# A change to a kernel

A Trainium2 kernel in raw Bass. Each change is traced through the code before it is run; then its result is given, and at the end why.

## The inputs

From the reference program:

~~~python
D_MODEL = 1024
BATCH = 1
SEQ = 512
DEPTH = 1
DEC_BATCH = 8
DEC_SEQ = 1
PAST_LEN = 256
PAGE_SIZE = 128
N_META = 16
MIX_WIDTH = D_MODEL
H_M = 4
D_V_M = MIX_WIDTH // 2 // H_M
D_QK_M = D_V_M // 2
H_DA = 4
D_V_DA = MIX_WIDTH // 2 // H_DA
D_QK_DA = D_V_DA // 2
CHUNK = 128
Q_BLOCK = 128
N_GROUPS = 4
EXPERTS_PER_GROUP = 8
N_EXPERTS = N_GROUPS * EXPERTS_PER_GROUP
TOP_K_IN_GROUP = 2
D_EXPERT = D_MODEL // 4
EPS = 1e-6
FORGET_BIAS = 3.0
PROJ_SIZES = (H_M * D_QK_M, H_M * D_QK_M, H_M * D_V_M, H_M * D_V_M, H_M, H_M,
              H_DA * 2 * D_QK_DA, H_DA * 2 * D_QK_DA, H_DA * D_V_DA)
PROJ_WIDTH = sum(PROJ_SIZES)
kernel_name = 'hymba_mlstm_diffattn_hmoe_step'
~~~

The reference program's inputs, by name, type and shape:

~~~text
x_prompt: float32 [1, 512, 1024]
x_sample: float32 [8, 1, 1024]
cache_k: float32 [1, 20, 128, 4, 128]
cache_v: float32 [1, 20, 128, 4, 128]
state_C: float32 [1, 8, 4, 128, 64]
state_n: float32 [1, 8, 4, 64]
state_m: float32 [1, 8, 4]
page_table: int32 [8, 2]
meta_tokens: float32 [16, 1024]
norm_mix: float32 [1, 1024]
w_in: float32 [1, 1024, 3080]
b_gates: float32 [1, 8]
head_norm_m: float32 [1, 128]
lambda_q1: float32 [1, 64]
lambda_k1: float32 [1, 64]
lambda_q2: float32 [1, 64]
lambda_k2: float32 [1, 64]
head_norm_da: float32 [1, 128]
w_out: float32 [1, 1024, 1024]
norm_ffn: float32 [1, 1024]
w_group: float32 [1, 1024, 4]
b_group: float32 [1, 4]
w_router: float32 [1, 1024, 32]
b_router: float32 [1, 32]
w_gate_e: float32 [1, 32, 1024, 256]
w_up_e: float32 [1, 32, 1024, 256]
w_down_e: float32 [1, 32, 256, 1024]
norm_final: float32 [1024]
~~~

## The kernel

This version passes the check below. Parts that the changes do not touch are left out, as marked.

~~~python
import math
from contextlib import ExitStack
import concourse.bass as bass
from concourse import mybir
D = 1024
SEQ = 512
NMETA = 16
NDEC = 8
PAST = 256
PAGE = 128
NPAGES = PAST // PAGE
NPOOL = 20
H = 4
DQ = 64
DV = 128
NEXP = 32
NGRP = 4
EPG = NEXP // NGRP
DE = 256
KC = D // 128
FC = DE // 128
EPS = 1e-6
LAM_INIT = 0.8 - 0.6 * math.exp(-0.3 * 0)
NT = SEQ // 128
# ... lines 25 to 27 left out
TOK = SEQ + N4
NTILES = NT + 1
SLOTS = 64
PAIRS = NEXP // 2
ASSIGN = 2 * (SEQ + NMETA + NDEC)
XBLOCKS = (ASSIGN - 1) // SLOTS
XPAIRS = (XBLOCKS + 1) // 2 + 1
XBLOCKS = 2 * XPAIRS
XROW = NEXP * SLOTS
DUMP = XROW + XBLOCKS * SLOTS
GROWS = DUMP + 256
SECOND = 1024
assert TOK <= SECOND
NPAIRS = GROWS // 128
NOROW = 1 << 20
NOROOM = 4096
MAXQ = (SEQ + NMETA + NDEC) // SLOTS
STATIC = PAIRS + 1
LASTLY = (T4, 0, 1, 2, 3)
NSETS = 3
EARLY = NSETS
FULL = 10
TURNS = [(n, n) for n in range(FULL + 1)] + [(FULL, PAIRS)] + [(n, n) for n in range(FULL + 1, PAIRS)]
STATIC = len(TURNS)
LAST = {n: i for i, (n, c) in enumerate(TURNS)}
W_COLS = dict(mqk=0, mv=512, mo=1024, gates=1536, dq=1544, dk=2056, dv=2568)
BLOCKS = ["dv", "dq", "dk", "mqk", "mv", "mo", "wo0", "wo1"]
PROJ = BLOCKS[:6]
FEATURE = ("dq", "dk", "mqk")
UNITS = [(j, h) for j in (4, 0, 1, 2, 3) for h in range(H)]
def nrows(j):
    return 128 if j < NT else N4
def col(j):
    return 128 * j
def schedule():
    order = [("xt", 0), ("xt", 1)]
    for m in range(NT):
        order += [("acc", "dv", m)] + ([("xt", m + 2)] if m + 2 < NTILES else [])
    order += [("small", "dv")]
    def block(b):
        items = [("acc", b, m) for m in range(4)] + [("small", b)]
        if b != "dv" and b != "mo":
            items += [("ft", b)]
        if b == "dk":
            items += [("tok", "dk", j) for j in range(NT)]
        if b == "mqk":
            items += [("tok", "mk", j) for j in range(NT)]
        return items
    dk = block("dk")
    order += block("dq") + [("gates",)]
    for m in range(4):
        order += [dk[m], ("decscore", 2 * m), ("decscore", 2 * m + 1)] + ([("rowexp",)] if m == 1 else [])
    order += dk[4:] + [("rows",)]
    mqk, mv, mo = block("mqk"), block("mv"), block("mo")
    back = [("rct",)] + mqk[:1] + [("decsm",)] + mqk[1:] + [("dect",)] + mv[:1] + [("decmix",)] + mv[1:3] + [("decmix2",)]
    back += mv[3:4] + [("decsel",)] + mv[4:] + mo[:2]
    halves = lambda items: [part for i in items for part in ([("pre",) + i[1:], i] if i[0] == "acc" else [i])]
    back = halves(back)
    work = {"pre": 4, "acc": 4, "small": 4, "decmix": 3, "decmix2": 3}
    done, selected = 0, False
    total = sum(work.get(i[0], 1) for i in back)
    whole, normed, prev = [], None, None
    for n, u in enumerate(UNITS):
        if prev:
            order.append(("tp",) + prev)
        order.append(("qk",) + u)
        if normed is not None:
            order.append(("ona", normed))
        while back and (n == len(UNITS) - 1 or done + work.get(back[0][0], 1) / 2 < total * (n + 1) / len(UNITS)):
            done += work.get(back[0][0], 1)
            selected |= back[0][0] == "decsel"
            order.append(back.pop(0))
        if normed is not None:
            order.append(("oa", normed))
            normed = None
        if prev:
            order.append(("pv",) + prev)
            whole += [prev[0]] if prev[1] == H - 1 else []
        if selected and whole and n < len(UNITS) - 1:
            normed = whole.pop(0)
            order.append(("hsa", normed))
        prev = u
    inner = tuple(i[1] for i in order if i[0] == "hsa")
    outer = [j for j in range(NTILES) if j not in inner]
    fill = iter(halves(mo[2:4]) + mo[4:] + [("wa", j, half) for j in range(NT) for half in range(2)] + [("wa", T4, 0)])
    more = lambda: [next(fill)]
    sig = iter([("sig", j, half) for j in range(NTILES) for half in range(2)])
    gate = lambda: [next(sig)]
    norm = lambda kind: [(kind, j) for j in outer]
    order += [("decay", 0)] + more() + [("tp",) + prev, ("mqk_s", 0)] + more() + [("pv",) + prev] + norm("hsa")
    order += [("decay", 1), ("mpa", 0)] + gate() + more() + [("mqk_s", 1)] + norm("ona") + more() + [("mpb", 0), ("decay", 2)]
    order += norm("oa") + gate() + more() + [("mpa", 1)] + gate() + more() + [("mqk_s", 2)] + gate() + more()
    order += [("mpb", 1), ("decay", 3), ("mdec1",)] + more() + [("mpa", 2)] + gate() + more() + [("mqk_s", 3), ("wsk",)] + more()
    order += [("mpb", 2)] + gate() + more() + [("mpa", 3)] + more() + [("mpb", 3)] + more()
    order += [("hs", 0), ("hs", 1)] + gate() + [("on", 0), ("mdec2",)] + more() + [("hs", 2), ("on", 1)] + gate() + [("ot", 0)]
    for j in range(NTILES):
        order += [(k, j + d) for k, d in (("hs", 3), ("on", 2), ("ot", 1)) if j + d < NTILES]
        norm = [("rt", j - 1), ("xn", j - 1)] if j else []
        order += norm + [("wo", j, 0)] if j == T4 else [("wo", j, 0)] + norm
        order += [("wo", j, 1)] if j < T4 else []
        order += gate() if j < 2 else []
        order += [("logit", j - 1)] if j else []
        order += [("mdec3",)] if j == 2 else []
    assert not list(fill) and not list(sig)
    order += [("rt", T4), ("xn", T4), ("logit", T4), ("cfin", 0), ("rank",), ("cfin", 1), ("invert",), ("order",), ("weights",)]
    order += [("cfin", 2)]
    return order
ORDER = schedule()
def small_bank(b):
    return "a0" if b == "mo" else "t"
def last_half(item):
    return item[0] == "wo" and (item[2] == 1 or item[1] == T4)
def banks_of(item):
    kind = item[0]
    if kind == "xt":
        return ("Sa",) if item[1] % 2 == 0 else ("Sb",)
    if kind == "acc":
        return ("a%d" % (item[2] % 2),)
    if kind in ("wo", "wa"):
        return ("a%d" % item[2],)
    if kind == "small":
        return (small_bank(item[1]),)
    if kind == "tp":
        return ("t", "m") if item[1] < NT else ("m",)
    if kind == "tok":
        return ("pt"[item[2] % 2],)
    if kind == "cfin":
        return ("Sa",) if item[1] == 2 else ()
    if kind == "rt":
        return ("Sb" if item[1] < T4 else "Sa",)
    return {"ot": ("Sa",), "gates": ("t", "p"), "ft": ("p",),
            "rct": ("t",), "decsm": ("t",), "dect": ("p",), "decmix": ("t",), "decmix2": ("p",), "decsel": ("t",), "qk": ("Sa", "Sb"), "pv": ("p",),
            "mqk_s": ("Sa", "Sb"), "mpa": ("t",), "mpb": ("p",), "oa": ("t",), "mdec2": ("t",),
            "logit": ("t",), "rank": ("p",), "invert": ("t",)}.get(kind, ())
def fillings():
    count, nth = {}, {}
    for item in ORDER:
        for b in banks_of(item):
            region = b.rstrip("2")
            nth[item, b] = count.get(region, 0)
            count[region] = count.get(region, 0) + 1
    return nth, count
NTH, TOTAL = fillings()
NCONST = 15
NFIN = 5
NSTATE = 3
def counted(match, base=0):
    return {item: base + n + 1 for n, item in enumerate(i for i in ORDER if match(i))}
RSQ = counted(lambda i: i[0] in ("hsa", "hs") or last_half(i), NTILES)
SUMS = counted(lambda i: i[0] in ("hsa", "hs"))
NORMED = counted(lambda i: i[0] in ("ona", "on"))
INNER = [i for i in ORDER[:ORDER.index(("decay", 0))] if i[0] == "hsa"]
OFF = [0, 512, 896, 1152]
def build(nc, x_prompt, x_sample, cache_k, cache_v, state_C, state_n, state_m, page_table, meta_tokens,
# ... lines 182 to 186 left out
    ALU, ACT, AX = mybir.AluOpType, mybir.ActivationFunctionType, mybir.AxisListType
    ctx = ExitStack()
    with ctx:
        def sb(name, shape, dt=f32):
            return ctx.enter_context(nc.sbuf_tensor(name, shape, dt))
        def sem(name):
            return ctx.enter_context(nc.semaphore(name))
        def dram(name, shape):
            return nc.dram_tensor(name, shape, f32, kind="Internal").ap()
# ... lines 196 to 203 left out
        XHT = sb("XHT", [128, 2 * NTILES * D + KC * TOK])
        X = XHT[:, 0:NTILES * D].rearrange("p (j d) -> p j d", d=D)
        HO = XHT[:, NTILES * D:2 * NTILES * D].rearrange("p (j d) -> p j d", d=D)
        hT = XHT[:, 2 * NTILES * D:].rearrange("p (k t) -> p k t", t=TOK)
        WS = sb("WS", [128, 18432])
        FT = sb("FT", [128, 12 * TOK])
        DVt = sb("DVt", [128, NTILES, H * DV])
        MVA = sb("MVA", [128, NTILES, H, DV + 1])
        MO = sb("MO", [128, NTILES, H * DV])
        MK = sb("MK", [128, NTILES, H * DQ])
# ... lines 214 to 226 left out
        RC = sb("RC", [128, NTILES, 68])
# ... lines 228 to 256 left out
        mqkT = FT[:, 8 * TOK:12 * TOK].rearrange("p (m t) -> p m t", t=TOK)
        feat = {"dq": dqT, "dk": dkT, "mqk": mqkT}
        hn = [HO[:, 0, :], HO[:, 1, :]]
        tokst = [HO[:, n // 2, 512 * (n % 2):512 * (n % 2) + 512] for n in range(6)]
        blkslot = [WS[:, 4096 * s:4096 * (s + 1)].rearrange("p (k n) -> p k n", n=512) for s in range(3)]
        SC = WS[:, 12288:18432]
        GB = SC[:, 0:H * TOK].rearrange("p (h t) -> p h t", t=TOK)
        WTs = [(SC[:, o:o + 1280], SC[0:NMETA, o + 1280:o + 1280 + TOK]) for o in (2208, 4040)]
        P2 = [SC[:, o:o + 2 * 528].rearrange("p (m s) -> p m s", m=2) for o in (2208, 4040)]
        AT = SC[:, 5096:5096 + 640].rearrange("p (b t) -> p b t", t=128)
        R = SC[:, 4040:4040 + TOK]
# ... lines 268 to 280 left out
        QB = WS[:, 10240:10240 + 2048].rearrange("p (b d) -> p b d", d=DQ)
        dvflat = DVt[:, :, :].rearrange("p a b -> p (a b)")
        sqd, junk2 = dvflat[:, 0:D], dvflat[:, D:2 * D]
        bank = [ctx.enter_context(nc.psum_tensor("bank%d" % n, [128, 512], f32)) for n in (0, 1)]
        Sps = ctx.enter_context(nc.psum_tensor("scores", [128, 2, 1024], f32))
        pt_, pp_ = (ctx.enter_context(nc.psum_tensor(n, [128, 512], f32)) for n in ("bank_t", "bank_p"))
        PS = {"a0": bank[0], "a1": bank[1], "t": pt_, "p": pp_, "m": Sps[:, 1, 896:1024]}
# ... lines 288 to 300 left out
        act_step, dve_step, pool_step, sp_step = (sem(n) for n in ("act_step", "dve_step", "pool_step", "sp_step"))
# ... lines 302 to 329 left out
        ho_ready = sem("ho_ready")
# ... lines 331 to 351 left out
        XG = [DVt[:, 0:2, :].rearrange("p a b -> p (a b)"), DVt[:, 2:4, :].rearrange("p a b -> p (a b)")]
        mvflat = MVA[:, :, :, :].rearrange("p a b c -> p (a b c)")
        YO = [mvflat[:, 0:D], mvflat[:, D:2 * D]]
        hflat = XHT[:, 2 * NTILES * D:]
        xT = [hflat[:, 2048 + 1024 * s:3072 + 1024 * s].rearrange("p (k t) -> p k t", t=128) for s in range(2)]
        SG = [dvflat[:, 2048 + 256 * s:2304 + 256 * s] for s in range(2)]
        AB = [mvflat[:, 2048 + 256 * s:2304 + 256 * s] for s in range(2)]
# ... lines 359 to 362 left out
        def piece(n):
            at[0] += n
            return moflat[:, at[0] - n:at[0]]
        L = Lt[:, :, :]
# ... lines 367 to 371 left out
        MM = piece(96).bitcast(bf16)
# ... lines 373 to 378 left out
        GONE = piece(NPAIRS)
        unsorted = at[0]
        CX = piece(32 * MAXQ)
# ... lines 382 to 397 left out
        def onehots(space, pairs):
            inp = space[:, 0:640].bitcast(bf16).rearrange("p (n r) -> p n r", r=128)
            hit = space[:, 640:640 + 10 * pairs].rearrange("p (n a) -> p n a", n=10)
            out = space[:, 640 + 10 * pairs:640 + 20 * pairs].bitcast(bf16).rearrange("p (n o a) -> p n o a", n=10, o=2)
            return inp, hit, out
# ... lines 403 to 405 left out
        TE = sb("TE", [1, XBLOCKS + 1], i32)
        TP = nold[0:1, 0, 0:NEXP].bitcast(i32)
        pw = sb("pw", [128, 2, NTILES])
        YG = [WS[:, 2 * D * j:2 * D * (j + 1)].rearrange("p (c d) -> p c d", c=2) for j in range(NTILES)]
        def before(eng, item, b):
            if NTH[item, b]:
                eng.wait_ge(freed[b.rstrip("2")], NTH[item, b])
        def after(eng, item, b):
            eng.wait_ge(filled[b.rstrip("2")], NTH[item, b] + 1)
        def drained(eng, item, b):
            eng.wait_ge(freed[b.rstrip("2")], NTH[item, b] + 1)
        def reuse(eng, done, turns):
            if not (isinstance(turns, int) and turns == 0):
                eng.wait_ge(done, turns)
        def count(kind, *rest):
            n = 0
            for item in ORDER:
                if item[0] == kind:
                    n += 1
                    if item[1:] == rest:
                        return n
        def further_blocks(eng):
            return eng.value_load(TE[0:1, XBLOCKS:XBLOCKS + 1], min_val=0, max_val=XBLOCKS)
        def further(eng, more, pair):
            with eng.If(more > 2):
                with eng.Fori(1, XPAIRS) as i:
                    with eng.If(more > 2 * i):
                        pair(i)
        DEC = [(b, p) for b in range(NDEC) for p in range(NPAGES)]
        UIDX = {u: n for n, u in enumerate(UNITS)}
        block = ctx.enter_context(nc.Block())
        @block.sync
        def _(sp):
            small = [(gffn[:, :], norm_ffn[0].rearrange("(p k) -> p k", k=KC)),
                     (bgi[:, :], b_gates[0, 0:H].rearrange("(h a) -> h a", a=1)),
                     (bgf[:, :], b_gates[0, H:2 * H].rearrange("(h a) -> h a", a=1)),
# ... lines 442 to 448 left out
                     (dr[S0:N4, 0:4], state_m[0])]
            small += [(lamv[:, n, :], v[0].partition_broadcast(128))
                      for n, v in enumerate((lambda_q1, lambda_k1, lambda_q2, lambda_k2))]
            def load_x(j):
                sp.dma_start(X[:, j, :], x_prompt[0, 128 * j:128 * (j + 1), :]).then_inc(x_in[j], 16)
            def load_block(n):
                b = BLOCKS[n]
                if n >= 3:
                    sp.wait_ge(block_used, n - 2)
                src = (w_out[0].rearrange("(k p) n -> p k n", k=KC)[:, :, 512 * int(b[2]):512 * int(b[2]) + 512]
                       if b[:2] == "wo" else
                       w_in[0].rearrange("(p k) n -> p k n", k=KC)[:, :, W_COLS[b]:W_COLS[b] + 512])
                sp.dma_start(blkslot[n % 3], src).then_inc(block_in[n % 3], 16)
            def gate(w, e):
                sp.dma_start(Wgu[w][:, 0], w_gate_e[0, e].rearrange("(p k) n -> p k n", k=KC)).then_inc(gate_in[w // 2], 16)
            def up(w, e):
                sp.dma_start(Wgu[w][:, 1], w_up_e[0, e].rearrange("(p k) n -> p k n", k=KC)).then_inc(up_in[w // 2], 16)
            def down(w, e):
                sp.dma_start(Wdn[w], w_down_e[0, e].rearrange("(p f) n -> p f n", f=FC)).then_inc(dn_in[w // 2], 16)
# ... lines 468 to 476 left out
            sp.wait_ge(dr_zeroed, 1)
            assert len(small) == NCONST
            for dst, src in small:
                sp.dma_start(dst, src, allow_slow_non_contiguous=True).then_inc(const_in, 16)
            load_block(2)
            for item in ORDER:
                kind = item[0]
                if kind == "small" and PROJ.index(item[1]) + 3 < len(BLOCKS):
                    load_block(PROJ.index(item[1]) + 3)
                if kind == "small":
                    drained(sp, item, small_bank(item[1]))
                    if item[1] == "dq":
                        sp.dma_start(dec_q, tokst[0][S0:N4]).then_inc(dq_out, 16)
                        sp.wait_ge(dq_out, 16)
                        for b in range(len(qring)):
                            sp.dma_start(qring[b], dec_q[b].partition_broadcast(128)).then_inc(q_in[b], 16)
                    elif item[1] == "dk":
                        s = tokst[1]
                        sp.dma_start(k_prompt[0, 0, 0:NMETA].rearrange("t h d -> t (h d)"),
# ... lines 496 to 502 left out
                    elif item[1] == "dv":
# ... lines 504 to 508 left out
                        sp.dma_start(v_sample[0, :, 0].rearrange("t h d -> t (h d)"),
                                     DVt[S0:N4, T4, :]).then_inc(v_out, 16)
                    elif item[1] == "mqk":
                        sp.dma_start(dec_mq, MQ4[S0:N4]).then_inc(dm_out, 16)
                        sp.dma_start(dec_mk, MK[S0:N4, T4, :]).then_inc(dm_out, 16)
                elif kind == "decscore" and item[1] + len(qring) < NDEC:
                    b = item[1]
                    sp.wait_ge(page_used, NPAGES * (b + 1))
                    sp.dma_start(qring[b], dec_q[b + len(qring)].partition_broadcast(128)).then_inc(q_in[b], 16)
                elif kind == "tok":
                    name, j = item[1:]
                    if name == "dk":
                        drained(sp, item, "pt"[j % 2])
                        sp.dma_start(k_prompt[0, 0, NMETA + 128 * j:NMETA + 128 * (j + 1)]
                                     .rearrange("t h d -> t (h d)"), tokst[2 + j]).then_inc(tok_out, 16)
                elif kind == "gates":
                    sp.wait_ge(rows_scan, 2)
                    sp.dma_start(g_rows, rG).then_inc(g_out, 16)
                    sp.dma_start(m_prompt[0, 0, :].rearrange("(h a) -> h a", a=1), rM[:, TOK - 1:TOK],
                                 allow_slow_non_contiguous=True).then_inc(m_out, 16)
                elif kind == "rows":
                    sp.wait_ge(g_out, 16)
                    sp.wait_ge(squares, NTILES)
                    sp.dma_start(GB, g_rows.rearrange("h t -> (h t)").partition_broadcast(128)
                                 .rearrange("p (h t) -> p h t", t=TOK)).then_inc(g_in, 16)
                elif kind == "dect":
                    sp.wait_ge(dec_coef, 1)
                    sp.dma_start(dec_ps.rearrange("(r a) -> r a", a=1), Sq[:, PAST:PAST + 1],
# ... lines 537 to 559 left out
                elif last_half(item):
# ... lines 561 to 565 left out
                    if j == 2:
                        drained(sp, ("rt", 1), "Sb")
                        gate(4, 4)
                    elif j == T4:
                        drained(sp, ("rt", 3), "Sb")
                        up(4, 4)
                elif kind == "xn":
# ... lines 573 to 577 left out
                    if j == 3:
                        gate(5, 5)
                        sp.wait_ge(fin_out, 16 * NSTATE)
                        up(3, 3)
                        down(3, 3)
                elif kind == "ot" and item[1] == 0:
                    after(sp, ("mpb", H - 1), "p")
                    after(sp, ("wa", T4, 0), "a0")
                    for load in (gate, up, down):
                        for w in range(2):
                            load(w, w)
            sp.wait_ge(block_used, len(BLOCKS))
            gate(2, 2)
            gate(3, 3)
            up(2, 2)
            down(2, 2)
# ... lines 594 to 609 left out
            def next_gate_up(n):
                ids[n] = [sp.value_load(TP[0:1, 2 * n + u:2 * n + u + 1], min_val=0, max_val=NEXP - 1) for u in range(2)]
                sp.wait_ge(gate_filled, LAST[n - NSETS] + 1)
                for u in range(2):
                    gate(2 * (n % NSETS) + u, ids[n][u])
                sp.wait_ge(gu_filled, LAST[n - NSETS] + 1)
                for u in range(2):
                    up(2 * (n % NSETS) + u, ids[n][u])
            next_gate_up(NSETS)
            for n in range(NSETS, PAIRS):
# ... lines 620 to 622 left out
                for u in range(2):
                    down(2 * (n % NSETS) + u, ids[n][u])
            more = further_blocks(sp)
            sp.wait_ge(dn_filled, LAST[PAIRS - 2] + 1)
            for j in range(NTILES):
                n = nrows(j)
                sp.dma_start(X[0:n, j, :], x_rows[128 * j:128 * j + n]).then_inc(x_back[j], 16)
            def further_pair(i):
                ids = [sp.value_load(TE[0:1, bass.DynSlice(2 * i + u, 1)], min_val=0, max_val=NEXP - 1) for u in range(2)]
                second = more - (2 * i + 1)
                def both(load, signal):
                    load(0, ids[0])
                    with sp.If(second > 0):
                        load(1, ids[1])
                    with sp.If(second < 1):
                        sp.nop().then_inc(signal[0], 16)
                sp.wait_ge(y0, i + (STATIC - 1))
                both(gate, gate_in)
                both(up, up_in)
                both(down, dn_in)
            further(sp, more, further_pair)
            sp.wait_ge(all_out, 1)
            src = out_rows.rearrange("(c t) d -> t c d", c=2)
            for c in range(2):
                sp.dma_start(YG[T4][S0:N4, c], src[SEQ + S0:SEQ + N4, c]).then_inc((x_back, y_in)[c][T4], 16)
            for j in range(NT):
                for c in range(2):
                    sp.dma_start(YG[j][:, c], src[128 * j:128 * (j + 1), c]).then_inc((x_back, y_in)[c][j], 16)
            for n, j in enumerate(LASTLY):
                if j < NT:
                    for half in range(2):
# ... lines 654 to 663 left out
        def _(pool):
            steps = [0]
            def link(ins):
                steps[0] += 1
                ins.then_inc(pool_step, 1)
                pool.wait_ge(pool_step, steps[0])
# ... lines 670 to 678 left out
            def decode_masks():
                for m, o in ((mask1, 0), (mask2, 16)):
                    link(pool.memset(m[:, :], 0.0))
                    for g in range(4):
                        link(pool.affine_select(out=m[:, :], in_=m[:, :], compare_op=ALU.not_equal, fill=1.0,
                                                base=-(36 * g + o), pattern=[[-1, H]], channel_multiplier=1))
                link(pool.memset(sel[:, :], 0.0))
                for g in range(4):
                    for h in range(H):
                        link(pool.affine_select(out=sel[:, S0:N4], in_=sel[:, S0:N4], compare_op=ALU.not_equal, fill=1.0,
                                                base=-(32 * g + h), pattern=[[-H, NDEC]], channel_multiplier=1))
                pool.nop().then_inc(sel_made, 1)
            def rsqrt(dst, src, width, wait_sem, wait_val):
                pool.wait_ge(wait_sem, wait_val)
                link(pool.tensor_scalar(dst, src, 1.0 / width, EPS, ALU.mult, ALU.add))
                n = dst.shape[1]
                pool.tensor_tensor(dst, dst, neghalf[0:dst.shape[0], 0:n], ALU.pow).then_inc(rsq, 1)
                roots[0] += 1
                pool.wait_ge(rsq, roots[0])
# ... lines 698 to 726 left out
            def gather(dst, cache, b, p, signal):
                pool.indirect_dma_start(
                    dst, None, cache[0].rearrange("n t h d -> (n t) (h d)"),
                    bass.IndirectOffsetOnAxis(ap=pages[:, b * NPAGES + p:b * NPAGES + p + 1].bitcast(u32), axis=0))\
                    .then_inc(signal, 16)
            pool.wait_ge(pages_ready, 1)
            for n, (b, p) in enumerate(DEC):
                if n >= 4:
                    pool.wait_ge(page_used, n - 3)
                gather(kring[n % 4], cache_k, b, p, page_in[n % 4])
                if n == 3:
                    decode_masks()
            for n, (b, p) in enumerate(DEC):
                if n < 4:
                    pool.wait_ge(page_used, n + 13)
# ... lines 742 to 747 left out
            for item in ORDER:
                kind = item[0]
                if kind == "decay":
# ... lines 751 to 759 left out
                    pool.wait_ge(decay_masked, h + 1)
                elif kind in ("hsa", "hs"):
                    j = item[1]
                    n = nrows(j)
                    heads = slice(4, 8) if kind == "hsa" else slice(0, 4)
                    rsqrt(rr8[0:n, j, heads], ss8[0:n, j, heads], DV, sums_ready, SUMS[item])
                elif last_half(item):
# ... lines 767 to 771 left out
            def fetch(i):
                s = i % 2
                c = TURNS[i][1]
                if i >= EARLY:
                    pool.wait_ge(ids_ready, 2)
                if i >= 2:
                    pool.wait_ge(xt_filled, i - 1)
                pool.indirect_dma_start(XG[s], None, tok_rows,
                                        bass.IndirectOffsetOnAxis(ap=slot_ids[:, c, 0:1].bitcast(u32), axis=0),
                                        bounds_check=TOK - 1, oob_is_err=False).then_inc(xg_in[s], 16)
            def store(i):
                s = i % 2
                c = TURNS[i][1]
                pool.wait_ge(y0, i + 1)
                pool.wait_ge(y1, i + 1)
                pool.indirect_dma_start(out_rows, bass.IndirectOffsetOnAxis(ap=slot_ids[:, c, 1:2].bitcast(u32), axis=0),
                                        YO[s], None, bounds_check=2 * SECOND - 1, oob_is_err=False).then_inc(y_out[s], 16)
            for i in range(3):
                fetch(i)
# ... lines 791 to 803 left out
            def further_pair(i):
# ... lines 805 to 807 left out
                pool.indirect_dma_start(XG[0], None, tok_rows,
                                        bass.IndirectOffsetOnAxis(ap=row_ids[:, :].bitcast(u32), axis=0),
                                        bounds_check=TOK - 1, oob_is_err=False).then_inc(xg_in[0], 16)
                pool.wait_ge(y0, y_due)
                pool.wait_ge(y1, y_due)
# ... lines 813 to 816 left out
                pool.indirect_dma_start(out_rows, bass.IndirectOffsetOnAxis(ap=out_ids[:, :].bitcast(u32), axis=0),
                                        YO[0], None, bounds_check=2 * SECOND - 1, oob_is_err=False).then_inc(y_out[0], 16)
                pool.wait_ge(y_out[0], out_due)
                pool.reg_add(out_due, out_due, 16)
            more = further_blocks(pool)
            further(pool, more, further_pair)
            pool.nop().then_inc(all_out, 1)
            for k, j in enumerate(LASTLY):
                n = nrows(j)
                rsqrt(rr[0:n, 10 + j:11 + j], ss[0:n, 10 + j:11 + j], D, fsq, k + 1)
        @block.scalar
        def _(act):
            steps = [0]
            def link(ins):
                steps[0] += 1
                ins.then_inc(act_step, 1)
                act.wait_ge(act_step, steps[0])
# ... lines 834 to 846 left out
            def copy(dst, src, scale=1.0):
                return act.activation(dst, src, ACT.Copy, scale=scale)
            for item in ORDER:
                kind = item[0]
                if kind == "gates":
# ... lines 852 to 861 left out
                    act.activation(rE[:, :], rE[:, :], ACT.Ln, bias=1.0).then_inc(rows_ln, 1)
                elif kind == "acc":
                    b, m = item[1:]
                    after(act, item, "a%d" % (m % 2))
                    src = PS["a%d" % (m % 2)]
                    if b in FEATURE:
                        scale = DQ ** -0.5 if b == "dq" or (b == "mqk" and m >= 2) else 1.0
                        ins = copy(feat[b][:, m, 0:512], src[:, :], scale)
                    elif b == "dv":
                        ins = copy(DVt[:, m, :], src[:, :])
                    elif b == "mv":
                        if m == 0:
                            act.wait_ge(page_used, len(DEC))
                        ins = copy(MVA[:, m, :, 0:DV], src[:, :].rearrange("p (h d) -> p h d", d=DV))
                    else:
                        if m == 0:
                            after(act, ("decsel",), "t")
                        ins = act.activation(MO[:, m, :], src[:, :], ACT.Exp, scale=-1.0)
                    ins.then_inc(freed["a%d" % (m % 2)], 1)
                elif kind == "small":
                    b = item[1]
                    r = small_bank(b)
                    after(act, item, r)
                    for u in range(2):
                        src = PS[r][64 * u:64 * u + N4, 0:256]
                        cols = slice(256 * u, 256 * u + 256)
                        if b == "dq":
                            ins = copy(tokst[0][0:N4, cols], src, DQ ** -0.5)
                        elif b == "dk":
                            ins = copy(tokst[1][0:N4, cols], src)
                        elif b == "mqk":
                            ins = copy(MK[0:N4, T4, :], src, DQ ** -0.5) if u else copy(MQ4, src)
                        elif b == "dv":
                            ins = copy(DVt[0:N4, T4, cols], src)
                        elif b == "mv":
                            ins = copy(MVA[0:N4, T4, 2 * u:2 * u + 2, 0:DV], src.rearrange("p (h d) -> p h d", d=DV))
                        else:
                            ins = act.activation(MO[0:N4, T4, cols], src, ACT.Exp, scale=-1.0)
                    ins.then_inc(freed[r], 1)
                elif kind == "ft":
                    b = item[1]
                    after(act, item, "p")
                    src = PS["p"][:, 0:4 * N4].rearrange("p (m t) -> p m t", t=N4)
                    copy(vT4[:, :, :] if b == "mv" else feat[b][:, :, 512:TOK], src).then_inc(freed["p"], 1)
                elif kind == "tok":
                    name, j = item[1:]
                    r = "pt"[j % 2]
                    after(act, item, r)
                    if name == "dk":
                        ins = copy(tokst[2 + j], PS[r][:, :])
                    else:
                        ins = copy(MK[:, j, :], PS[r][:, 0:256])
                    ins.then_inc(freed[r], 1)
                elif kind == "rowexp":
# ... lines 916 to 920 left out
                    act.activation(lam[:, 2:4], lam[:, 0:2], ACT.Exp).then_inc(lam_exp, 1)
                elif kind == "rct":
                    after(act, item, "t")
                    copy(RC[:, 0:NT, :], PS["t"][:, 0:NT * 68].rearrange("p (j r) -> p j r", r=68))
                    copy(RC[0:N4, T4, :], PS["t"][0:N4, NT * 68:NTILES * 68]).then_inc(freed["t"], 1)
                elif kind == "decsm":
                    act.wait_ge(dec_max, 1)
                    act.activation(Sq[:, 0:PAST + 1], Sq[:, 0:PAST + 1], ACT.Exp, bias=dcol[:, 1:2],
                                   accum_out=dcol[:, 2:3]).then_inc(dec_exp, 1)
                elif kind == "qk":
# ... lines 931 to 935 left out
                    P = P2[u % 2]
# ... lines 937 to 977 left out
                elif item == ("cfin", 2):
                    after(act, item, "Sa")
                    copy(cfin, Sps[:, 0, 0:H * DQ].rearrange("p (h d) -> p h d", d=DQ))
                    copy(nfin, Sps[0:1, 0, 256:512]).then_inc(freed["Sa"], 1)
                elif kind in ("hsa", "hs"):
                    j = item[1]
                    n = nrows(j)
                    if SUMS[item] > 1:
                        act.wait_ge(sums_ready, SUMS[item] - 1)
                    if kind == "hsa":
                        drained(act, ("pv", j, H - 1), "p")
                        drained(act, ("decsel",), "t")
                        after(act, ("decmix2",), "p")
                    else:
                        drained(act, ("mpa", H - 1), "t")
# ... lines 993 to 995 left out
                    else:
                        drained(act, ("pv",) + UNITS[-1], "p")
                        act.wait_ge(v_out, 16 * 6)
                        junk_rows = sqd[0:n, 0:512]
                    first = 4 if kind == "hsa" else 0
                    for u in range(4):
                        c = slice(DV * (first + u), DV * (first + u + 1))
# ... lines 1003 to 1029 left out
            def first_half(i):
                s = i % 2
                act.wait_ge(dn_filled, i + 1)
                if i >= 2:
                    act.wait_ge(y_out[s], 16 * (i // 2))
                copy(YO[s][:, 0:512], Sps[:, 0, 0:512]).then_inc(y0, 1)
# ... lines 1036 to 1047 left out
            def further_pair(i):
                act.wait_ge(gu_filled, i + STATIC)
                act.activation(SG[0], PS["p"][:, 0:DE], ACT.Silu).then_inc(silu_done, 1)
                act.wait_ge(at_filled, i + STATIC)
                copy(aT[0], Sps[:, 1, 512:768].rearrange("p (f t) -> p f t", t=128)).then_inc(at_evac, 1)
                act.wait_ge(dn_filled, i + STATIC)
                copy(YO[0][:, 0:512], Sps[:, 0, 0:512]).then_inc(y0, 1)
# ... lines 1055 to 1065 left out
        def _(dve):
            v = nc.vector
            steps = [0]
            def link(ins):
                steps[0] += 1
                ins.then_inc(dve_step, 1)
                dve.wait_ge(dve_step, steps[0])
# ... lines 1073 to 1092 left out
            def tbanks(item):
                if banks_of(item) == ("a0", "a1"):
                    return [("a0", bank[0]), ("a1", bank[1])]
                b = banks_of(item)[0]
                return [(b, Sps[:, b == "Sb", 0:512]), (None, Sps[:, b == "Sb", 512:1024])]
# ... lines 1098 to 1169 left out
            def mask_products(b, m, dst):
                dve.wait_ge(sel_made, 1)
                after(dve, item, b)
                v.tensor_tensor(dst.rearrange("p (h d) -> p h d", d=DV), PS[b][:, :].rearrange("p (h d) -> p h d", d=DV),
                                m[:, :, None].to_broadcast([128, H, DV]), ALU.mult).then_inc(freed[b], 1)
# ... lines 1175 to 1188 left out
            def rows_found(pairs):
                n = pairs.stop - pairs.start
                tile, row = PS["t"][:, 0:n], PS["t"][:, n:2 * n]
                gone = GONE[:, pairs]
                link(v.tensor_scalar(gone, tile, 0.0, float(NOROW), ALU.is_equal, ALU.mult))
                link(v.scalar_tensor_tensor(gone, tile, 128.0, gone, ALU.mult, ALU.add))
                link(v.tensor_tensor(slot_ids[:, pairs, 1], gone, row, ALU.add))
                return v.tensor_scalar(slot_ids[:, pairs, 0], slot_ids[:, pairs, 1], NOROW | SECOND - 1, None, ALU.bitwise_and)
            for item in ORDER:
# ... lines 1198 to 1249 left out
                elif kind == "decscore":
# ... lines 1251 to 1259 left out
                    if b == NDEC - 1:
                        dve.wait_ge(page_used, len(DEC))
                        link(v.memset(MVA[:, :, :, DV:DV + 1], 1.0))
                elif kind == "decsm":
# ... lines 1264 to 1293 left out
                elif kind == "qk":
# ... lines 1295 to 1299 left out
                    P = P2[u % 2]
# ... lines 1301 to 1322 left out
                elif kind in ("mpa", "mpb"):
                    h = item[1]
                    if item == ("mpa", 0):
                        dve.wait_ge(sums_ready, len(INNER))
                    b = "t" if kind == "mpa" else "p"
                    after(dve, item, b)
# ... lines 1329 to 1346 left out
                elif kind in ("ona", "on"):
                    j = item[1]
                    n = nrows(j)
                    att = kind == "ona"
                    dve.wait_ge(rsq, RSQ["hsa" if att else "hs", j])
                    ho = HO[0:n, j, 512:1024] if att else HO[0:n, j, 0:512]
                    hd = ho.rearrange("p (u d) -> p u d", d=DV)
# ... lines 1354 to 1396 left out
                    def first(onehot, vals, best, width, tmp):
                        bw = lambda a: a[:, :, None].to_broadcast([128, NTILES, width])
                        link(v.tensor_tensor(tmp, vals, bw(best), ALU.is_equal))
                        link(v.tensor_tensor(tmp, tmp, kiota[:, None, 0:width].to_broadcast([128, NTILES, width]), ALU.mult))
                        link(v.tensor_reduce(key, tmp, AX.X, ALU.max))
                        link(v.tensor_tensor(onehot, tmp, bw(key), ALU.is_equal))
# ... lines 1403 to 1511 left out
            def late_rows():
                gsum, ex, p1 = c5[1], c5[5], c5[7]
                dve.wait_ge(gexp, 2)
                link(v.tensor_reduce(gsum, Gx, AX.X, ALU.add))
                link(v.tensor_scalar(p1, ex, 1.0, None, ALU.add))
                link(v.tensor_tensor(p1, p1, gsum, ALU.mult))
                link(v.reciprocal(pw[:, 0, :], p1))
                link(v.tensor_tensor(pw[:, 1, :], pw[:, 0, :], ex, ALU.mult))
                dve.wait_ge(late_filled, 1)
                rows_found(slice(EARLY, NPAIRS)).then_inc(ids_ready, 1)
            def rows_in(dst):
                for half in range(2):
                    ins = v.tensor_tensor(dst[:, 4 * half:4 * half + 4, :],
                                          bank[half][:, :].rearrange("p (k t) -> p k t", t=128),
                                          gffn[:, 4 * half:4 * half + 4, None].to_broadcast([128, 4, 128]), ALU.mult)
                return ins
            def rows_of(i):
                s = i % 2
                dve.wait_ge(xt_filled, i + 1)
                if i >= 2:
                    dve.wait_ge(gu_filled, i - 1)
                rows_in(xT[s]).then_inc(xt_evac, 1)
            def second_half(i):
                s = i % 2
                dve.wait_ge(dn_filled, i + 1)
                if i >= 2:
                    dve.wait_ge(y_out[s], 16 * (i // 2))
                v.tensor_copy(YO[s][:, 512:1024], Sps[:, 0, 512:1024]).then_inc(y1, 1)
            def finish(k):
                j = LASTLY[k]
                r = slice(0, 128) if j < NT else slice(S0, N4)
                dve.wait_ge(rsq, 4 * NTILES + k + 1)
                if k == 0:
                    dve.wait_ge(gfin_in, 16)
                for c in ((slice(0, D),) if j == T4 else (slice(0, 512), slice(512, D))):
                    v.scalar_tensor_tensor(X[r, j, c], X[r, j, c], rr[r, 10 + j:11 + j], gfin[r, c],
                                           ALU.mult, ALU.mult).then_inc(yfin, 1)
# ... lines 1549 to 1562 left out
            def further_pair(i):
                dve.wait_ge(xt_filled, i + STATIC)
                rows_in(xT[0]).then_inc(xt_evac, 1)
                dve.wait_ge(silu_done, i + STATIC)
                v.tensor_tensor(AB[0], SG[0], PS["p"][:, DE:2 * DE], ALU.mult).then_inc(act_done, 1)
                dve.wait_ge(dn_filled, i + STATIC)
                v.tensor_copy(YO[0][:, 512:1024], Sps[:, 0, 512:1024]).then_inc(y1, 1)
# ... lines 1570 to 1588 left out
        def _(pe):
            def transpose_rows(rows, item, j):
                n = nrows(j)
                names = banks_of(item)
                for half in range(2):
                    b = names[min(half, len(names) - 1)]
                    if half == 0 or len(names) == 2:
                        before(pe, item, b)
                    dst = bank[half][:, :] if len(names) == 2 else Sps[:, b == "Sb", 512 * half:512 * half + 512]
                    for k in range(4):
                        mm = pe.transpose(dst[:, 128 * k:128 * k + n], rows[0:n, 4 * half + k:D:KC], ident[0:n, 0:n])
                    if len(names) == 2 or half == 1:
                        mm.then_inc(filled[b], 1)
            def find_rows(buffers, pairs):
                in_onehot, _, pair_onehot = buffers
                for n in range(10):
                    mm = pe.matmul(PS["t"][:, 0:2 * pairs], in_onehot[:, n, :],
                                   pair_onehot[:, n].rearrange("p o a -> p (o a)"), start=(n == 0), stop=(n == 9))
                return mm
            def mix_values(dst, rows):
                before(pe, item, dst)
                for b in rows:
# ... lines 1611 to 1621 left out
            for item in ORDER:
# ... lines 1623 to 1706 left out
                elif kind == "decsm":
                    pe.wait_ge(page_used, len(DEC))
                    before(pe, item, "t")
                    for p in range(NPAGES):
# ... lines 1711 to 1750 left out
                elif kind == "tp":
                    j, h = item[1:]
                    n = 128 if j < NT else NMETA
                    P = P2[UIDX[j, h] % 2]
# ... lines 1755 to 1819 left out
                elif kind == "oa":
                    j = item[1]
                    n = nrows(j)
                    pe.wait_ge(ho_ready, NORMED["ona", j])
                    before(pe, item, "t")
                    for k in range(4):
# ... lines 1826 to 1848 left out
                elif kind == "ot":
                    j = item[1]
                    n = nrows(j)
                    pe.wait_ge(ho_ready, NORMED["on", j])
                    before(pe, item, "Sa")
                    for k in range(4):
# ... lines 1855 to 1909 left out
            def rows_out(src):
                for k in range(KC):
                    mm = pe.transpose(bank[k // 4][:, 128 * (k % 4):128 * (k % 4) + 128], src[:, k:D:KC], ident[:, :])
                return mm
            def gate_up(gu, rows, w, due):
                for g, (loaded, done) in enumerate(((gate_in, gate_filled), (up_in, gu_filled))):
                    pe.wait_ge(loaded[w // 2], due)
                    for k in range(KC):
                        for u in range(2):
                            mm = pe.matmul(gu[64 * u:64 * u + 64, DE * g:DE * g + DE], rows[:, k, 64 * u:64 * u + 64],
                                           Wgu[w + u][:, g, k, :], start=(k == 0), stop=(k == KC - 1))
                    mm.then_inc(done, 1)
            def turned(src):
                for f in range(FC):
                    mm = pe.transpose(Sps[:, 1, 512 + 128 * f:640 + 128 * f], src[:, f:DE:FC], ident[:, :])
                return mm
            def down(act_t, w):
                for half in range(2):
                    for f in range(FC):
                        for u in range(2):
                            mm = pe.matmul(Sps[64 * u:64 * u + 64, 0, 512 * half:512 * half + 512],
                                           act_t[:, f, 64 * u:64 * u + 64],
                                           Wdn[w + u][:, f, 512 * half:512 * half + 512],
                                           start=(f == 0), stop=(f == FC - 1))
                return mm
            def xt(i):
                pe.wait_ge(xg_in[i % 2], 16 * (i // 2) + 16)
                if i:
                    pe.wait_ge(xt_evac, i)
                rows_out(XG[i % 2]).then_inc(xt_filled, 1)
            def dn(i):
                n = TURNS[i][0]
                w = 2 * (n % NSETS)
                pe.wait_ge(at_evac, i + 1)
                if i:
                    pe.wait_ge(y0, i)
                    pe.wait_ge(y1, i)
                pe.wait_ge(dn_in[n % NSETS], 32 * (n // NSETS) + 32)
                down(aT[i % 2], w).then_inc(dn_filled, 1)
# ... lines 1949 to 1972 left out
            def further_pair(i):
                pe.wait_ge(xg_in[0], 16 * i + 16 * ((STATIC + 1) // 2))
                rows_out(XG[0]).then_inc(xt_filled, 1)
                pe.wait_ge(xt_evac, i + STATIC)
                gate_up(PS["p"], xT[0], 0, 32 * i + 32 * ((PAIRS + NSETS - 1) // NSETS))
                pe.wait_ge(act_done, i + STATIC)
                turned(AB[0]).then_inc(at_filled, 1)
                pe.wait_ge(at_evac, i + STATIC)
                pe.wait_ge(dn_in[0], 32 * i + 32 * ((PAIRS + NSETS - 1) // NSETS))
                down(aT[0], 0).then_inc(dn_filled, 1)
# ... lines 1983 to 1986 left out
_INS = ["x_prompt", "x_sample", "cache_k", "cache_v", "state_C", "state_n", "state_m", "page_table", "meta_tokens",
# ... lines 1988 to 1990 left out
_OUTS = [(1, SEQ, D), (NDEC, 1, D), (1, 1, NMETA + SEQ, H, 2 * DQ), (1, 1, NMETA + SEQ, H, DV), (1, 1, H, DV, DQ),
         (1, 1, H, DQ), (1, 1, H), (1, NDEC, 1, H, 2 * DQ), (1, NDEC, 1, H, DV), (1, NDEC, H, DV, DQ),
         (1, NDEC, H, DQ), (1, NDEC, H)]
def kernel(**inputs):
# ... lines 1995 to 1999 left out
    for name in _INS:
        a = _np.ascontiguousarray(inputs[name])
        arrays["in_" + name] = a
        args.append(nc.dram_tensor("in_" + name, a.shape, mybir.dt.from_np(a.dtype), kind="ExternalInput").ap())
    for i, shape in enumerate(_OUTS):
        args.append(nc.dram_tensor("out_%d" % i, shape, mybir.dt.float32, kind="ExternalOutput").ap())
# ... lines 2006 to 2009 left out
~~~

## The check

Each version is built for the chip and then run in the instruction-level simulator with its race detector on. The run must end, and the outputs must be finite and agree with the reference within bounds. A version can fail by a data race, a semaphore race, a deadlock, NaN or inf, wrong values, a read of memory that it has not written, or a refusal by the build. The simulator fills memory that was never written with NaN and refuses most reads of bytes that still belong to an earlier tile.

## Change 1, to the kernel above

~~~diff
--- before.py
+++ after.py
@@ -77,36 +77,36 @@
     order += block("dq") + [("gates",)]
     for m in range(4):
         order += [dk[m], ("decscore", 2 * m), ("decscore", 2 * m + 1)] + ([("rowexp",)] if m == 1 else [])
-    order += dk[4:] + [("rows",)]
     mqk, mv, mo = block("mqk"), block("mv"), block("mo")
-    back = [("rct",)] + mqk[:1] + [("decsm",)] + mqk[1:] + [("dect",)] + mv[:1] + [("decmix",)] + mv[1:3] + [("decmix2",)]
-    back += mv[3:4] + [("decsel",)] + mv[4:] + mo[:2]
     halves = lambda items: [part for i in items for part in ([("pre",) + i[1:], i] if i[0] == "acc" else [i])]
-    back = halves(back)
-    work = {"pre": 4, "acc": 4, "small": 4, "decmix": 3, "decmix2": 3}
-    done, selected = 0, False
-    total = sum(work.get(i[0], 1) for i in back)
-    whole, normed, prev = [], None, None
-    for n, u in enumerate(UNITS):
+    a, b, c = halves(mqk[:4]), halves(mv[:4]), halves(mo[:2])
+    small = {m[4][1]: [m[4]] for m in (mqk, mv)}
+    ft = {m[5][1]: [m[5]] for m in (mqk, mv)}
+    tok = [[i] for i in mqk[6:]]
+    order += dk[4:5] + a[:1] + dk[5:] + [("rows",)]
+    beside = [[("rct",)] + a[1:2], a[2:3] + [("decsm",)], a[3:4], a[4:5], a[5:6], a[6:7], a[7:], small["mqk"],
+              b[:1] + ft["mqk"] + tok[0], b[1:2] + tok[1] + tok[2], b[2:3] + tok[3] + [("dect",)], b[3:4],
+              [("decmix",)] + b[4:5], b[5:6], [("decmix2",)] + b[6:7], b[7:] + [("decsel",)],
+              c[:1] + small["mv"], c[1:2] + ft["mv"], c[2:3], c[3:]]
+    whole, summed, normed, prev = [], None, None, None
+    for u, work in zip(UNITS, beside):
         if prev:
             order.append(("tp",) + prev)
         order.append(("qk",) + u)
-        if normed is not None:
-            order.append(("ona", normed))
-        while back and (n == len(UNITS) - 1 or done + work.get(back[0][0], 1) / 2 < total * (n + 1) / len(UNITS)):
-            done += work.get(back[0][0], 1)
-            selected |= back[0][0] == "decsel"
-            order.append(back.pop(0))
+        if summed is not None:
+            order.append(("ona", summed))
+        order += work
         if normed is not None:
             order.append(("oa", normed))
-            normed = None
+        normed, summed = summed, None
         if prev:
             order.append(("pv",) + prev)
             whole += [prev[0]] if prev[1] == H - 1 else []
-        if selected and whole and n < len(UNITS) - 1:
-            normed = whole.pop(0)
-            order.append(("hsa", normed))
+        if ("decsel",) in order and whole and u != UNITS[-1]:
+            summed = whole.pop(0)
+            order.append(("hsa", summed))
         prev = u
+    order += [("oa", normed)] if normed is not None else []
     inner = tuple(i[1] for i in order if i[0] == "hsa")
     outer = [j for j in range(NTILES) if j not in inner]
     fill = iter(halves(mo[2:4]) + mo[4:] + [("wa", j, half) for j in range(NT) for half in range(2)] + [("wa", T4, 0)])
@@ -119,13 +119,13 @@
     order += norm("oa") + gate() + more() + [("mpa", 1)] + gate() + more() + [("mqk_s", 2)] + gate() + more()
     order += [("mpb", 1), ("decay", 3), ("mdec1",)] + more() + [("mpa", 2)] + gate() + more() + [("mqk_s", 3), ("wsk",)] + more()
     order += [("mpb", 2)] + gate() + more() + [("mpa", 3)] + more() + [("mpb", 3)] + more()
-    order += [("hs", 0), ("hs", 1)] + gate() + [("on", 0), ("mdec2",)] + more() + [("hs", 2), ("on", 1)] + gate() + [("ot", 0)]
+    order += [("hs", 0), ("hs", 1), ("on", 0)] + more() + [("hs", 2), ("on", 1), ("mdec2",), ("ot", 0)] + gate()
     for j in range(NTILES):
         order += [(k, j + d) for k, d in (("hs", 3), ("on", 2), ("ot", 1)) if j + d < NTILES]
         norm = [("rt", j - 1), ("xn", j - 1)] if j else []
         order += norm + [("wo", j, 0)] if j == T4 else [("wo", j, 0)] + norm
         order += [("wo", j, 1)] if j < T4 else []
-        order += gate() if j < 2 else []
+        order += gate() if j < 3 else []
         order += [("logit", j - 1)] if j else []
         order += [("mdec3",)] if j == 2 else []
     assert not list(fill) and not list(sig)
~~~

### Trace

1. The hunks in order.
   - Hunk 1 replaces the weighted distribution of `back` by the fixed list `beside`, one entry per unit. It moves `("pre","mqk",0)` between `small dk` and `ft dk`. It splits `small`, `ft` and `tok` away from the accumulations, and delays each `oa` by one unit. Banks a0, a1, t and p are touched through `NTH`, with tables `RSQ`, `SUMS`, `NORMED` and `INNER`.
   - Hunk 2, first line, moves `("mdec2",)` (bank t) behind `("on", 1)` and drops one of that line's two `gate()` calls.
   - Hunk 2, second line, changes `gate() if j < 2` to `gate() if j < 3`. It touches the order of the `sig` items, and so `MO` through them.

2. Is `beside` complete? `UNITS` has 5·4 = 20 entries. The list has 8 entries up to `small["mqk"]`, 3 with the `tok` items, `b[3:4]`, four from `decmix` through `decsel`, and 4 for `c`, which is 20. `zip` therefore drops nothing. `a` and `b` have 8 items each and `c` has 4. `mqk[6:]` has four `tok` items, used as tok[0] to tok[3]. `mv[5]` exists, because the block gives `ft` to everything except dv and mo.

3. Do the interleaved accumulations share a bank wrongly? `acc` uses `a%d` of m%2. The sequence stays pre 0, acc 0, pre 1, acc 1 and so on within each block, and `pre` owns no count in `banks_of`. Between `("pre","mqk",0)` and its `acc` lie only `ft dk` (p), the dk `tok` items (p and t), `rows` (no bank), qk (Sa, Sb) and `rct` (t). None touches a0. `("pre","mo",0)` comes after `("acc","mv",3)`, and `small mv` uses t. No foreign group enters the open one.

4. Are the weight blocks present? mqk is block 3, loaded at `small dv` once `block_used` reaches 1. mo is block 5 in slot 2, loaded at `small dk` once `block_used` reaches 3. The early `pre mo 0` follows that load in `ORDER` by most of a phase. Block 7 goes to slot 1 at `small mv` behind `sp.wait_ge(block_used, n - 2)`, which is 5, counting mv itself. The PE lines that wait on `block_in` and raise `block_used` are left out; the printed side is consistent.

5. Can the rings that lie in MVA and MO be overwritten early? ACT waits `act.wait_ge(page_used, len(DEC))` before `acc mv 0`, and `after(act, ("decsel",), "t")` before `acc mo 0`. `decsel` sits in entry 16 and `acc mo 0` in entry 18, so the wait points backwards in order and does not block itself.

6. Run the norm pipeline.
   - End of unit 15: `decsel` is in the order and `whole` = [4, 0, 1]. hsa 4 is issued.
   - Unit 16: ona 4, no `oa`, pv of unit 15 completes tile 2, hsa 0.
   - Unit 17: ona 0, oa 4, hsa 1.
   - Unit 18: ona 1, oa 0, hsa 2.
   - Unit 19: ona 2, oa 1, and no new `hsa` because of `u != UNITS[-1]`.
   - After the loop: oa 2.

   `inner` is (4, 0, 1, 2) and `outer` is [3]. Every `ona` follows its `hsa` and every `oa` follows its `ona`. `INNER` has length 4, and `("mpa", 0)` waits for exactly those sums. PE waits `NORMED["ona", j]`, computed from the same order.

7. Do the iterators run out evenly? `fill` has 4 + 1 + 8 + 1 = 14 items. The `more()` calls are 2, 2, 3, 2, 1 and 3 over the lines from decay 0 to mpb 3, which is 13, plus 1 in the `hs` line, giving 14. `sig` has 10 items. Six `gate()` calls precede the `hs` line, one is in it and three are in the loop, so 10 again. The assertion `not list(fill) and not list(sig)` holds, but it checks only the number, not the place.

8. Place of each `sig` item. Gates 1 to 6 give (0,0), (0,1), (1,0), (1,1), (2,0), (2,1). Gate 7, after `("ot", 0)`, gives (3,0). The gate at j = 0 gives (3,1), at j = 1 (4,0), at j = 2 (4,1).

9. Place of each `on` item. on 0 and on 1 are in the `hs` line, after tiles 0 and 1 are gated. The loop places `("on", j + 2)` at the head of trip j. Trip 0 has on 2, with (2,1) done. Trip 1 has on 3, with (3,1) done at the end of trip 0. Trip 2 starts with on 4, then ot 3, wo 2 half 0, rt 1, xn 1, wo 2 half 1, and only then `gate()`, which is ("sig", 4, 1). In the earlier order that item stood in trip 1, ahead of on 4.

10. Does on 4 need ("sig", 4, 1)? ACT leaves only `ACT.Exp, scale=-1.0` in MO, so MO holds exp(-o) and the gate still has to be finished into a sigmoid. The bodies of `sig` and the tail of `on` are left out. Which item can use the gate can still be bounded. `mpa`/`mpb` cannot, since in the earlier order tile 3 was gated after mpb 3. `hs` cannot, since there hs 4 in trip 1 preceded (4,1). The next consumer is `ot`, which transposes HO after `ho_ready`, raised by the norm items. Only `on` remains, working on `HO[0:n, j, 0:512]`.

11. Could a wait rescue it? If `on` waited for a count raised by ("sig", 4, 1) on its own queue, it would hang. The printed `on` head waits only `rsq`. Pool's printed kinds leave no place for `sig` apart from cut lines inside other branches. A reciprocal fits the Vector queue; the Trainium skill warns that ScalarE's Reciprocal has accuracy issues. With both items on one in-order queue, on 4 reads tile 4 first and the later item rewrites MO when nobody needs it. The bytes were written by ACT in `small mo`, so they are finite. They hold an unfinished gate, exp(-o), where the finished gate belongs.

12. What does that reach? Tile 4 holds the meta and decode rows. `ot 4`, `wo 4`, the routing and `x_sample`'s outputs follow from it, so a first-order error in half the gate columns survives into the decode outputs.

13. Does moving mdec2 add a fault? Its bank t is counted by `NTH`. It still precedes hs 4 in trip 1 and every later t user (logit 0). Its body is left out; nothing printed breaks.

14. Weighing: steps 2 to 7 and 13 close on their lines. The finding in steps 8 to 11 holds on every schedule, because it is program order. A hang would be the alternative only if the unseen `on` waits for a `sig` count. The forecast is finite, wrong decode outputs.

Verdict before the run: it gives wrong values (chance of passing: 10 in 100).

### Result

The version failed with a data race.

~~~text
RaceCondition: Single-core race (core 0)
WRITE(MO) without proper synchronization with prior op READ(MO) which is DVE instruction #389, but this WRITE is only synchronized with DVE instructions through #388.
Prior Instruction I-3009 : DVE TensorTensor wait:S[dve_step]>=245 out=[dt.float32@XHT_set+9216:[[14656, 40], [1, 512]]] in=[dt.float32@XHT_set+9216:[[14656, 40], [1, 512]], dt.float32@MO_set+2048:[[2560, 40], [1, 512]]] op=AluOpType.mult  update:S[ho_ready]++1
Current Instruction I-3020 : DVE TensorScalarPtr wait:S[freed_a0]>=13 out=[dt.float32@MO_set+2304:[[2560, 40], [1, 256]]] in=[dt.float32@MO_set+2304:[[2560, 40], [1, 256]], 1] op0=AluOpType.add reverse0=False op1=AluOpType.bypass reverse1=False apply_transpose=False is_tensor_scalar_addr=False is_scalar_tensor_tensor=False is_tensor_tensor_scan=False negate_second_output=False  update:S[dve_step]++1
~~~

## Trying a fix

Steps 9 to 11 found this. I-3009, DVE #389, is on 4 reading MO columns 2048 to 2559 on 40 rows; I-3020 is ("sig", 4, 1), writing 2304 to 2559. The detector reports the late write, synchronized only through #388, before any value is compared.

~~~diff
--- before.py
+++ after.py
@@ -126,5 +126,5 @@
         order += norm + [("wo", j, 0)] if j == T4 else [("wo", j, 0)] + norm
         order += [("wo", j, 1)] if j < T4 else []
-        order += gate() if j < 3 else []
+        order += gate() + (gate() if j == 1 else []) if j < 2 else []
         order += [("logit", j - 1)] if j else []
         order += [("mdec3",)] if j == 2 else []
~~~

Trip 1 now takes ("sig", 4, 0) and ("sig", 4, 1), so both halves of tile 4 are finished before trip 2 issues on 4. The three loop gates still exhaust the ten items, and (3,1) still precedes on 3. No bank filling moves, and every line from hunk 1 and the mdec2 move stays. The remaining risk is a second fault in the left-out mdec2 body or in the late tail, which the stopped run did not reach. Chance of passing: 87 in 100.

The patched version passed the check.

The run confirms that placing ("sig", 4, 1) ahead of on 4 removes the race, and that the other moves of change 1 pass together; it proves none alone, and the patched version was not run on a chip. The patch cures the order without a new wait. It gives up the gate in trip 2: (4,0) and (4,1) now stand back to back in trip 1. The printed order shows no other misplaced gate. The opening sentence of the try goes too far: steps 9 to 11 found the misplaced item, but not the race that the message reports.

## Why change 1 failed

The checker asks for a wait or an explicit drain even between a read and a later write of the same bytes on one engine, as between these two DVE instructions. Before change 1 the question did not arise: two gates in the `hs` line put the last `sig` item in trip 1, so both halves of tile 4's gate were updated before their reader, and the reader's wait on `dve_step` could cover them. The late item had only a count of `freed_a0` to wait for, which says nothing about that reader.

A chip would be harmed (not run). In queue order the product takes MO from `ACT.Exp, scale=-1.0` before 1 has been added, so half of tile 4's gate is unfinished, whatever becomes of the overlap.

The trace in hindsight. Steps 8 to 10 reach the misplaced item exactly. Step 11 picked the wrong failure. It says "With both items on one in-order queue, on 4 reads tile 4 first and the later item rewrites MO when nobody needs it", and so took queue order as enough for a write after a read. It never asked which wait orders that rewrite after the read.

The printed code pointed to the question. DVE's `link` raises `dve_step` and then waits for it after a single instruction, a sign that neighbours on that queue are not taken as ordered. PE waits `ho_ready` after the norm items, which orders PE and not DVE. Step 14 then weighed only a hang against wrong values and left the race out, though the run stopped at the race before any output was compared.

Step 7's total of 13 is right, but its split is not: the five lines hold 2, 2, 3, 3 and 3 `more()` calls. The patched version leaves the lines from hunk 1 and the move of mdec2 in place and passed, which agrees with steps 2 to 7 and 13 in finding no fault there.

To carry over. When a reordering of a schedule puts an in-place update after its reader on the same engine, check for a wait on the reader's completion or an explicit drain between them as well as for the value read, because this checker can report the unordered write before any value is compared.
